# A change to a kernel

A Trainium2 kernel in raw Bass. Each change is traced through the code before it is run; then its result is given, and at the end why.

## The inputs

From the reference program:

~~~python
D_MODEL = 1024
BATCH = 1
SEQ = 256
DEPTH = 2
BLOCK = 128
EPS = 1e-6
NEG = -1e30
MLA_HEADS = 8
MLA_Q_RANK = 256
MLA_KV_RANK = 128
MLA_NOPE = 64
MLA_ROPE = 32
MLA_V = 64
MLA_WIDTH = MLA_HEADS * MLA_V
ROPE_THETA = 10000.0
SWA_HEADS = 8
SWA_KV_HEADS = 2
SWA_GROUP = SWA_HEADS // SWA_KV_HEADS
SWA_HEAD_DIM = 64
SWA_WINDOW = 128
SWA_WIDTH = SWA_HEADS * SWA_HEAD_DIM
SWA_KV_WIDTH = SWA_KV_HEADS * SWA_HEAD_DIM
DIFF_HEADS = 4
DIFF_HEAD_DIM = 64
DIFF_WIDTH = DIFF_HEADS * 2 * DIFF_HEAD_DIM
REL_BUCKETS = 32
REL_MAX_DIST = 128
REL_HEADS = SWA_HEADS + DIFF_HEADS
N_BRANCH = 3
IN_SPLITS = (MLA_Q_RANK, MLA_KV_RANK, MLA_ROPE, MLA_WIDTH,
             SWA_WIDTH, SWA_KV_WIDTH, SWA_KV_WIDTH, SWA_WIDTH,
             DIFF_WIDTH, DIFF_WIDTH, DIFF_WIDTH, DIFF_WIDTH,
             N_BRANCH * D_MODEL)
IN_COLS = sum(IN_SPLITS)
N_EVEN = (DEPTH + 1) // 2
N_ODD = DEPTH // 2
LRU_WIDTH = D_MODEL // 2
LRU_BLOCKS = 8
LRU_BLOCK = LRU_WIDTH // LRU_BLOCKS
TOP_K = 2
def setup_inputs(seed=0):
    out = dict(first_inputs(seed))
    for name, value in second_inputs(seed + 1).items():
        if name != "x":
            out[name + "_2"] = value
    return out
def setup_inputs(seed=0):
    import zlib
    import numpy as np
    out = dict(_drawn_inputs(seed))
    spreads = {}
    factors = {'g_q': 4.65,
     'sink': 8.0,
     'norm_mix_2': 2.936,
     'norm_ffn_2': 2.77,
     'norm_final_2': 8.11,
     'ev_ga_b_2': 8.0,
     'ev_gx_b_2': 8.0,
     'ev_f_b_2': 15.131,
     'od_gate_b_2': 5.156,
     'od_head_norm_2': 4.667}
    for name, (base, spread) in spreads.items():
        noise = np.random.default_rng([zlib.crc32(name.encode()), seed]).standard_normal(out[name].shape)
        drawn = base * np.exp(spread * noise) if base else spread * noise
        out[name] = __import__('jax').numpy.asarray(drawn.astype(out[name].dtype))
    for name, factor in factors.items():
        out[name] = (out[name] * factor).astype(out[name].dtype)
    return out
~~~

## The kernel

This version passes the check below. Parts that the changes do not touch are left out, as marked.

~~~python
from contextlib import ExitStack
import numpy as np
import concourse.bass as bass
from concourse import mybir
F32 = mybir.dt.float32
F32R = mybir.dt.float32r
I32 = mybir.dt.int32
U32 = mybir.dt.uint32
ALU = mybir.AluOpType
ACT = mybir.ActivationFunctionType
AX_X = mybir.AxisListType.X
P = 128
EPS = 1e-6
NEG = -1e30
HEAD = 64
ROPE = 32
# ... lines 17 to 47 left out
    before = (j < i)
# ... lines 49 to 56 left out
    def tick(self, sem, *step, by=1):
        self.counts[sem.name] = self.counts.get(sem.name, 0) + by
        self.counts[(sem.name, *step)] = self.counts[sem.name]
        return by
    def when(self, sem, *step):
        return self.known.get((sem.name, *step), 1)
def two_blocks(nc, A, C, out, known):
    _, S, D = A["x"].shape
    L = A["w_in"].shape[0]
    KD, NT = D // P, S // P
# ... lines 67 to 70 left out
    tick, when = ticks.tick, ticks.when
# ... lines 72 to 94 left out
    PIECE, PIECES = KD * P, 4
    with ExitStack() as over:
# ... lines 97 to 100 left out
        left_hi, left_lo = (sb("left_" + n, KD, S, dt=F32R, within=over) for n in ("hi", "lo"))
# ... lines 102 to 137 left out
    sq_flat = sb("sq", KD * S, within=dense)
    probs = split(sq_flat, 4, NT, S)
    sq = split(sq_flat, KD, S)
# ... lines 141 to 166 left out
    before, iota = mean[256], mean[128]
# ... lines 168 to 213 left out
    gq, gk, glog = place(4, S), place(4, S), place(4, S)
    gv = place(NT, 1024)
# ... lines 216 to 221 left out
    lr = place(S)
# ... lines 223 to 226 left out
    gz, go = place(8, S), place(8, S)
# ... lines 228 to 232 left out
    vec_at, rows = {}, []
# ... lines 234 to 245 left out
    def vec(name, i, n=1):
        a = vec_at[name] + i
        return vecs[:, a:a + n]
# ... lines 249 to 274 left out
    rtok = few(8)
# ... lines 276 to 285 left out
    psum_ready = sem("psum_ready")
    act_step, dve_step, ada_step = sem("act_step"), sem("dve_step"), sem("ada_step")
    weighted_step = sem("weighted_step")
    x_ready, h_ready, sq_ready, rstd_ready = sem("x_ready"), sem("h_ready"), sem("sq_ready"), sem("rstd_ready")
    upper_ready, lower_ready = sem("upper_ready"), sem("lower_ready")
    h_upper_ready, h_split = sem("h_upper_ready"), sem("h_split")
    left_hi_ready, left_ready = sem("left_hi_ready"), sem("left_ready")
    piece_hi_ready, piece_ready = sem("piece_hi_ready"), sem("piece_ready")
    lame_ready, root_ready = sem("lame_ready"), sem("root_ready")
    rstd_row = sem("rstd_row")
    vecs_ready, mod_ready, const_ready = sem("vecs_ready"), sem("mod_ready"), sem("const_ready")
    ada_ready, modsum_ready = sem("ada_ready"), sem("modsum_ready")
    scaled_rows = sem("scaled_rows")
    proj_ready, sum_turned, prob_scaled = sem("proj_ready"), sem("sum_turned"), sem("prob_scaled")
    tanh_ready, modrow_ready, c_in = sem("tanh_ready"), sem("modrow_ready"), sem("c_in")
    z_ready, cn_ready, rope_ready = sem("z_ready"), sem("cn_ready"), sem("rope_ready")
# ... lines 302 to 321 left out
    def item(key, src, shape=None, copies=None):
# ... lines 323 to 339 left out
    ADA_UNITS = [u for _, u in ADA_LATER.items()]
    ADA_SLOW = [u for _, u in ADA_SPREAD.items()]
# ... lines 342 to 349 left out
        if (key, l) in ADA_LATER:
# ... lines 351 to 359 left out
        for key, a, b in edges:
# ... lines 361 to 405 left out
    for n, key in enumerate(EVEN_IN):
# ... lines 407 to 417 left out
    for n, key in enumerate(ODD_IN):
# ... lines 419 to 429 left out
        for key in [(name, l) for name in names] + [("gcols", l, i) for i in range(12)] + \
# ... lines 431 to 435 left out
        key, j = uppers[n]
# ... lines 437 to 457 left out
        key, j = pieces[n]
# ... lines 459 to 463 left out
    def wrote(*key):
        tick(psum_ready, *key)
        return 1
    def psum(eng, *key):
        eng.wait_ge(psum_ready, when(psum_ready, *key))
        return bank[known.get(("bank", *key), 0)]
# ... lines 470 to 484 left out
    SCALE = {"a": float(HEAD + ROPE) ** -0.5, "b": HEAD ** -0.5, "c": HEAD ** -0.5, "f": HEAD ** -0.5}
# ... lines 486 to 562 left out
    def _(pe):
# ... lines 564 to 566 left out
        def claim(group, key, freed_by, *step):
            n = order[group][turn[group] % 4]
            turn[group] += 1
            if n in busy:
                pe.wait_ge(busy[n][0], busy[n][1])
            busy[n] = (freed_by, when(freed_by, *step))
            ticks.counts[("bank", *key)] = n
            return bank[n]
# ... lines 575 to 580 left out
        def chunk(key, group, freed_by, step, K, left, right, cols=S, rows=P, base=0, fresh=None):
            b = claim(group, key, freed_by, *step)
            for k in range(K):
                if fresh:
                    pe.wait_ge(h_ready, when(h_ready, *fresh, k))
                m = nc.tensor.matmul(b[base:base + rows, 0:cols], left(k), right(k), start=(k == 0), stop=(k == K - 1))
            m.then_inc(psum_ready, wrote(*key))
            return b
        def mean_square(key, n, scale, tile=sq, first=0, halfway=lambda: None):
# ... lines 590 to 601 left out
        def token_squares(key):
            b = claim("gemm", ("ms", *key), rstd_ready, *key)
            for k in range(KD):
                pe.wait_ge(sq_ready, when(sq_ready, *key, k))
                m = token_square(b, 0, sq, k, 1024, k == 0, k == KD - 1)
            m.then_inc(psum_ready, wrote("ms", *key))
        def spread(key, first, n, freed_by, *step, group="gemm"):
            pe.wait_ge(rstd_ready, when(rstd_ready, *key))
            b = claim(group, ("r", *key, first), freed_by, *step)
            for t in range(n):
                m = nc.tensor.matmul(b[:, P * t:P * t + P], rtok[:, first + t:first + t + 1].broadcast_to([P, P]), ident,
                                     start=True, stop=True)
            m.then_inc(psum_ready, wrote("r", *key, first))
        def keep_busy(n):
            b = order["attn"][turn["attn"] % 4]
            pe.wait_ge(*busy[b])
            for _ in range(n):
                nc.tensor.matmul(bank[b][:, 0:P], mean[1024], ident, start=True, stop=True)
        ms_bank = {}
        def mean_square_part(key, k, group):
            if k == 0:
                ms_bank[key] = claim(group, ("ms", *key), rstd_ready, *key)
            pe.wait_ge(sq_ready, when(sq_ready, *key, k))
            m = token_square(ms_bank[key], 0, sq, k, 1024, k == 0, k == KD - 1)
            if k == KD - 1:
                m.then_inc(psum_ready, wrote("ms", *key))
# ... lines 628 to 647 left out
                        upper_used[first[tile] + j] = ticks.counts["psum_ready"]
# ... lines 649 to 671 left out
        def project_piece(item_key, j, key, freed_by, fresh=None):
            w = take_piece(item_key, j, KD, P)
            b = claim("gemm", key, freed_by, *key)
            for k in range(KD):
                if fresh:
                    pe.wait_ge(left_ready, when(left_ready, *fresh, k))
                m = product(b[:, 0:S], [t[:, k] for t in w], (left_hi[:, k], left_lo[:, k]), k == 0, k == KD - 1)
            m.then_inc(psum_ready, wrote(*key))
            release_piece(item_key, j)
# ... lines 681 to 694 left out
        def modulation_rows(i):
            b = claim("attn", ("modrow", i), modrow_ready, i)
            for k in range(KD):
                if k % 4 == 0:
                    w = take("ada", 0, 2 * i + k // 4)
                group = slice(32 * (k % 4), 32 * (k % 4) + 32)
# ... lines 701 to 734 left out
        def scores(u):
# ... lines 736 to 738 left out
            pe.wait_ge(proj_ready, when(proj_ready, "kn", l, 3))
            pe.wait_ge(proj_ready, when(proj_ready, "krows", l))
# ... lines 741 to 744 left out
        def pair_scores(*pair):
            banks = [claim("attn", ("s", br, l, i), scored, br, l, i) for br, l, i, _ in pair]
            br, l = pair[0][0:2]
            pe.wait_ge(proj_ready, when(proj_ready, "kb" if br == "b" else "kc", l, 0 if br == "b" else 3))
# ... lines 749 to 765 left out
        def values(u):
# ... lines 767 to 769 left out
            pe.wait_ge(proj_ready, when(proj_ready, "vc", l, 1))
# ... lines 771 to 775 left out
        def pair_values(u, w):
# ... lines 777 to 779 left out
            pe.wait_ge(proj_ready, when(proj_ready, *(("va", l, 1) if br == "a" else ("vb", l))))
# ... lines 781 to 838 left out
        for l in range(L):
# ... lines 840 to 871 left out
            pe.wait_ge(proj_ready, when(proj_ready, "kr", l))
# ... lines 873 to 883 left out
            for m_ in range(2):
                pe.wait_ge(proj_ready, when(proj_ready, "qr", l, m_))
# ... lines 886 to 898 left out
            for name in ("zb", "qc", "kc", "vc", "zc"):
                for j in range(2):
# ... lines 901 to 906 left out
                    if name + "1" * j == "zb":
                        b = claim("gemm", ("vb", l), proj_ready, "vb", l)
                        pe.wait_ge(proj_ready, when(proj_ready, "vbt", l))
# ... lines 910 to 929 left out
            for i in range(4):
                pe.wait_ge(sq_ready, when(sq_ready, "sub", l, i, 0))
                m = token_square(b, 2 * i, subsq, i, 128, i == 0, True)
            m.then_inc(psum_ready, wrote("ms", "sub", l))
            for c in range(2, KD):
                branch_out("b", l, c)
                if c in (3, 4):
                    spread(("sub", l), 4 * (c - 3), 4, dve_step, "sub", l, 2 * (c - 3) + 1)
# ... lines 938 to 942 left out
            project(*rows_of[0:3], fresh=("y", l))
            for c in range(3, KD):
                project(rows_of[c])
                mean_square_part(("post", l), c - 3, "attn")
            for c in range(KD - 3, KD):
                mean_square_part(("post", l), c, "attn")
# ... lines 949 to 955 stand in the diff
                for b, (name, c, tile) in zip(banks, targets):
                    w = take_piece((tile,), c % 2, KD, P)
                    m = product(b[:, 0:S], [t[:, k] for t in w], (left_hi[:, k], left_lo[:, k]), k == 0, k == KD - 1)
# ... lines 959 to 965 stand in the diff
        for k in range(KD):
            if k == KD // 2:
                spread(("mix", 0), 0, NT, rstd_row, "mix", 0, group="attn")
            m = nc.tensor.matmul(b[:, 0:S], flogw[:, k], h[:, k], start=(k == 0), stop=(k == KD - 1))
        m.then_inc(psum_ready, wrote("flog"))
        def project_rows(name):
            for c in range(4):
                project_piece((name + "1" * (c // 2),), c % 2, (name, c), scaled_rows)
# ... lines 974 to 997 left out
        def fox_values(i):
# ... lines 999 to 1003 left out
            pe.wait_ge(proj_ready, when(proj_ready, "vf", i // 4))
# ... lines 1005 to 1022 left out
        pe.wait_ge(scaled_rows, when(scaled_rows, "kf", 3))
# ... lines 1024 to 1054 left out
        def up(i):
            for j in range(2):
                b = claim("gemm", ("up", i, j), hidden_ready, "scaled", i, j)
                for a, name in enumerate(("f1", "f3")):
                    w = take_piece((name, i), j, KD, P)
                    for k in range(KD):
                        if i == j == a == 0:
                            pe.wait_ge(left_ready, when(left_ready, "ffn", 0, k))
# ... lines 1063 to 1066 left out
                    if i == j == 0 and a == 0:
                        mean_square_part(("ffn", 0), KD - 1, "gemm")
                    elif i == j == 0:
                        spread(("ffn", 0), 0, NT, rstd_row, "ffn", 0)
        up(0)
        for i in range(NF):
            if i + 1 < NF:
                up(i + 1)
            for j in range(2):
                pe.wait_ge(hidden_ready, when(hidden_ready, "parts", i, j))
                down(i, j, i == NF - 1 and j == 1)
# ... lines 1078 to 1096 stand in the diff
                              lambda k: lr[0:16, :])
        for j in range(4):
            project_tokens_pieces(("gv" + str(j) * (j > 0),), ("gv", j), proj_ready)
        def turn_keys(p):
            pe.wait_ge(gla_dve, when(gla_dve, "kstate", 2 * p + 1))
            b = claim("gemm", ("kst", p), gla_act, "kst", p)
# ... lines 1103 to 1106 left out
        def chunk_scores(p):
            b = claim("gemm", ("gs", p), gscore_ready, p)
            for n in range(4):
                hd, tok = 2 * p + n // 2, slice(P * (n % 2), P * (n % 2) + P)
# ... lines 1111 to 1122 left out
        def head_outputs(hd):
            b = claim("attn", ("go", hd), gla_act, "o", hd)
            pe.wait_ge(gscore_ready, when(gscore_ready, hd // 2))
            for t in range(NT):
                for e in range(2):
                    at = S * e + P * t
                    nc.tensor.matmul(b[:, at:at + P], gv[:, t, S * hd + P * e:S * hd + P * e + P], gscore[:, hd, t],
                                     start=True, stop=False, skip_group_check=True)
                    for n in range(max(2 * t, 1), 2 * t + 2):
                        pe.wait_ge(gstate_ready, when(gstate_ready, hd // 2, n - 1))
                        tok = slice(S * e + 64 * n, S * e + 64 * n + 64)
                        m = nc.tensor.matmul(b[:, tok], gstate[:, n - 1, hd, P * e:P * e + P],
                                             qdec[:, hd, 64 * n:64 * n + 64], start=False, stop=True,
# ... lines 1136 to 1142 stand in the diff
        chunk_states(0)
        gate_piece(1)
        turn_keys(1)
        chunk_scores(1)
        head_outputs(0)
# ... lines 1148 to 1151 left out
        def head_squares(p):
            b = claim("gemm", ("ms", "gla", p), rstd_ready, "gla", p)
            for hd in (2 * p, 2 * p + 1):
                for e in range(2):
                    pe.wait_ge(sq_ready, when(sq_ready, "gla", hd, e))
                    m = token_square(b, 2 * (hd % 2), sq, 2 * hd + e, 256, hd % 2 == 0 and e == 0, e == 1)
# ... lines 1158 to 1170 left out
        def token_logits(c):
            if c == 0:
                logits.append(claim("attn", ("logitsT",), route_ready, "logits"))
            pe.wait_ge(weighted_step, when(weighted_step, "odout", c))
# ... lines 1175 to 1195 left out
        for g in range(2):
            pe.wait_ge(weighted_step, when(weighted_step, "odout", 4 * g + 3))
# ... lines 1198 to 1459 left out
    def _(act):
# ... lines 1461 to 1482 left out
        def squares(key, n, src, ready, behind=lambda k: None):
# ... lines 1484 to 1487 left out
        def two(s, *key):
            tick(s, *key[:-1], key[-1])
            tick(s, *key[:-1], key[-1] + 1)
            return 2
        def pair_squares(key, src, ready):
            for c in range(0, KD, 2):
                act.wait_ge(*ready(c + 1))
                nc.scalar.activation(sq[:, c:c + 2], src[:, c:c + 2], ACT.Square).then_inc(sq_ready, two(sq_ready, *key, c))
        def piece_upper(n):
            if n >= len(pieces):
                return
            i = where[pieces[n][0]]
            act.wait_ge(slot_loaded[i % RING], loaded_at[i])
            if n >= PIECES:
                act.wait_ge(psum_ready, piece_used[n - PIECES])
            src = piece_source(n)
            nc.scalar.activation(piece_tiles(n, *src.shape[1:])[0], src, ACT.Copy)\
                .then_inc(piece_hi_ready, tick(piece_hi_ready, n))
# ... lines 1506 to 1519 left out
        def row_root(*key, slot):
            b = psum(act, "r", *key, 0)
            nc.scalar.activation(rstd[:, slot], b[:, 0:S], ACT.Copy).then_inc(rstd_row, tick(rstd_row, *key))
        def pair_uppers(key):
            for c in range(0, KD, 2):
                act.wait_ge(h_ready, when(h_ready, *key, c + 1))
                nc.scalar.activation(left_hi[:, c:c + 2], h[:, c:c + 2], ACT.Copy)\
                    .then_inc(left_hi_ready, two(left_hi_ready, *key, c))
# ... lines 1528 to 1537 left out
        def copy_out(key, dst, n=S):
            b = psum(act, *key)
            nc.scalar.activation(dst, b[0:dst.shape[0], 0:n], ACT.Copy).then_inc(proj_ready, tick(proj_ready, *key))
        def half_tanh(key, dst):
            b = psum(act, *key)
            nc.scalar.activation(dst, b[:, 0:S], ACT.Tanh, scale=0.5).then_inc(tanh_ready, tick(tanh_ready, *key))
        def exps(u):
# ... lines 1545 to 1548 left out
            for t in range(NT):
                s = src[:, S * t:S * t + S] if br == "a" else sbias[:, n % 2, t]
                m = nc.scalar.activation(probs[:, n % 4, t], s, ACT.Exp, bias=nmx[:, n % 4, t:t + 1],
                                         scale=SCALE["a"] if br == "a" else 1.0, accum_out=den[:, n % 4, t:t + 1])
# ... lines 1553 to 1574 left out
        def squared_out(u):
            br, l, i, _ = u
            if br == "c":
                b = psum(act, "o", br, l, i)
                nc.scalar.activation(subsq[:, i // 2], b[:, 0:S], ACT.Square)\
                    .then_inc(sq_ready, tick(sq_ready, "sub", l, i // 2, 0))
                nc.scalar.activation(o["c"][:, i // 2], b[:, 0:S], ACT.Copy)\
                    .then_inc(oc_ready, tick(oc_ready, "sq", l, i // 2))
# ... lines 1583 to 1602 left out
        def upper_rows(br, l):
            act.wait_ge(o_ready, when(o_ready, "b", l, 7))
            nc.scalar.activation(o_parts(br)[0], o[br], ACT.Copy).then_inc(o_upper_ready, tick(o_upper_ready, br, l))
        for l in range(L):
# ... lines 1607 to 1611 left out
            else:
                token_root("pre", l)
                for k in range(KD):
                    act.wait_ge(h_ready, when(h_ready, "pre", l, k))
                    nc.scalar.activation(h_hi(k), h[:, k], ACT.Identity, bias=mod[:, k:k + 1])\
                        .then_inc(h_upper_ready, tick(h_upper_ready, "pre", l, k))
            if l == 0:
                def rows_upper(c):
                    act.wait_ge(h_ready, when(h_ready, "pre", l, c + 1))
                    nc.scalar.activation(h_hi(c, 2), h[:, c:c + 2], ACT.Copy)\
                        .then_inc(h_upper_ready, two(h_upper_ready, "pre", l, c))
# ... lines 1623 to 1637 left out
            for c, key in enumerate((("cq", l, 0), ("cq", l, 1), ("ckv", l, 0))):
                b = psum(act, *key)
                name = ("q", l, c) if c < 2 else ("kv", l, 0)
                nc.scalar.activation(sq[:, c], b[:, 0:S], ACT.Square).then_inc(sq_ready, tick(sq_ready, *name))
# ... lines 1642 to 1659 left out
            def reversed_rows(name, c, dst):
                b = psum(act, name, l, c)
                nc.scalar.activation(split(dst, NT, P), split(b[:, 0:S], NT, P)[:, :, ::-1], ACT.Copy)\
                    .then_inc(proj_ready, tick(proj_ready, name, l, c))
            for c in range(4):
                reversed_rows("qb", c, qb[:, c])
            def two_heads(name, c, dst):
                b = psum(act, name, l, c)
                nc.scalar.activation(dst(2 * c)[0:HEAD], b[0:HEAD, 0:S], ACT.Copy)
                nc.scalar.activation(dst(2 * c + 1)[0:HEAD], b[HEAD:P, 0:S], ACT.Copy)\
                    .then_inc(proj_ready, tick(proj_ready, name, l, c))
# ... lines 1671 to 1691 left out
            if l == 0:
                modulation(0, 4)
                act.wait_ge(lru_dve, when(lru_dve, "lam_abs"))
                nc.scalar.activation(lru_p, lru_p, ACT.Exp, scale=-1.0).then_inc(lru_act, tick(lru_act, "lam"))
# ... lines 1696 to 1706 left out
            for j in range(2):
                b = psum(act, "vc", l, j)
                nc.scalar.activation(vc[:, :, 256 * j:256 * j + 256], b.rearrange("p (t n) -> p t n", t=NT), ACT.Copy)\
                    .then_inc(proj_ready, tick(proj_ready, "vc", l, j))
# ... lines 1711 to 1713 left out
            every = krope[HEAD:HEAD + ROPE].unsqueeze(1).broadcast_to([ROPE, 4, S])
            nc.scalar.activation(kn[HEAD:HEAD + ROPE], every, ACT.Copy)
            nc.scalar.activation(gates[HEAD:HEAD + ROPE, 20:24], every, ACT.Copy)\
                .then_inc(proj_ready, tick(proj_ready, "krows", l))
# ... lines 1718 to 1728 left out
            for c in range(KD):
                act.wait_ge(y_ready, when(y_ready, "sum", l, c))
                nc.scalar.activation(h_hi(c), gates[:, c], ACT.Copy).then_inc(h_upper_ready, tick(h_upper_ready, "y", l, c))
            act.wait_ge(mod_ready, when(mod_ready, "gpost", l))
            for c in range(KD):
                b = psum(act, "out", l, c)
                nc.scalar.activation(sq[:, c], b[:, 0:S], ACT.Square, scale=0.5)\
                    .then_inc(sq_ready, tick(sq_ready, "post", l, c))
# ... lines 1737 to 1744 left out
        for c in range(0, KD, 2):
            act.wait_ge(x_ready, when(x_ready, "l", L - 1, c + 1))
            nc.scalar.activation(sq[:, c:c + 2], x[:, c:c + 2], ACT.Square).then_inc(sq_ready, two(sq_ready, "mix", 0, c))
            act.wait_ge(weighted_step, when(weighted_step, "l", L - 1, c + 1))
            nc.scalar.activation(left_hi[:, c:c + 2], h[:, c:c + 2], ACT.Copy)\
                .then_inc(left_hi_ready, two(left_hi_ready, "mix", 0, c))
# ... lines 1751 to 1753 left out
        act.wait_ge(psum_ready, when(psum_ready, "ms", "mix", 0))
# ... lines 1755 to 1765 left out
        def lru_gate(g, c):
            b = psum(act, "lru", g, c)
            nc.scalar.activation((rg, ig)[g][:, c], b[:, 0:S], ACT.Tanh, scale=0.5,
                                 bias=halfb[:, 4 * g + c:4 * g + c + 1]).then_inc(lru_act, tick(lru_act, "gate", g, c))
# ... lines 1770 to 1772 left out
        nc.scalar.activation(tmp[:, 0], tmp[:, 0], ACT.Exp, scale=-1.0).then_inc(lru_act, tick(lru_act, "fexp"))
# ... lines 1774 to 1786 left out
        nc.scalar.activation(ug, rg, ACT.Tanh).then_inc(lru_act, tick(lru_act, "tanh"))
# ... lines 1788 to 1793 left out
        nc.scalar.activation(ug, ug, ACT.Sqrt, scale=-1.0).then_inc(lru_act, tick(lru_act, "root"))
# ... lines 1795 to 1811 left out
        def fox_v(j):
            b = psum(act, "vf", j)
            for t in range(NT):
                m = nc.scalar.activation(vf[:, t, 256 * j:256 * j + 256], b[:, 256 * t:256 * t + 256], ACT.Copy,
                                         scale=rtok[:, t:t + 1])
            m.then_inc(proj_ready, tick(proj_ready, "vf", j))
# ... lines 1818 to 1834 left out
        def row_upper(k):
            left_upper(("ffn", 0), k, h[:, k], weighted_step, when(weighted_step, "evout", k), into=row_hi)
            piece_upper(EVOUT + k + PIECES)
        squares(("ffn", 0), KD, x, lambda k: (x_ready, when(x_ready, "evout", k)), behind=row_upper)
        token_root("ffn", 0)
        row_root("ffn", 0, slot=0)
        GQ0 = piece_no[("gq",), 0]
        for p in range(UP, GQ0):
            (name, *i), j = pieces[p]
            if name == "f3":
                n = 2 * i[0] + j
                act.wait_ge(hidden_ready, when(hidden_ready, "scaled", i[0], j))
                nc.scalar.activation(silu[:, n % 4], silu[:, n % 4], ACT.Silu).then_inc(silu_ready, tick(silu_ready, "ffn", n))
# ... lines 1848 to 1872 stand in the diff
            act.wait_ge(gla_dve, when(gla_dve, "b", hd))
            nc.scalar.activation(qdec[:, hd], glog[:, hd], ACT.Exp).then_inc(gla_act, tick(gla_act, "eb", hd))
            nc.scalar.activation(kintra[:, hd], glog[:, hd], ACT.Exp, scale=-1.0)\
                .then_inc(gla_act, tick(gla_act, "enb", hd))
            nc.scalar.activation(decay[:, hd], glog[:, hd, 63:256:64], ACT.Exp).then_inc(gla_act, tick(gla_act, "decay", hd))
            for n in range(CHUNKS):
                nc.scalar.activation(kstate[:, hd, 64 * n:64 * n + 64], glog[:, hd, 64 * n:64 * n + 64], ACT.Exp,
                                     scale=-1.0, bias=glog[:, hd, 64 * n + 63:64 * n + 64])\
                    .then_inc(gla_act, tick(gla_act, "es", hd))
        key_row("gq", 0)
        key_row("gq", 1)
        for c in range(4):
            b = psum(act, "glog", c)
            nc.scalar.activation(glog[:, c], b[:, 0:S], ACT.Identity, bias=vec("od_gate_b_2", c))\
                .then_inc(gla_act, tick(gla_act, "glog", c))
        act.wait_ge(gla_dve, when(gla_dve, "abs"))
        nc.scalar.activation(kintra, kintra, ACT.Exp, scale=-1.0).then_inc(gla_act, tick(gla_act, "exp"))
        key_row("gq", 2)
        act.wait_ge(gla_dve, when(gla_dve, "one"))
        nc.scalar.activation(kintra, kintra, ACT.Ln).then_inc(gla_act, tick(gla_act, "ln"))
        key_row("gq", 3)
        key_row("gk", 0)
        for hd in range(4):
            head_decays(hd)
            if hd < 3:
                key_row("gk", hd + 1)
        for j in range(4):
            values_out(j)
        def keys_out(p):
            b = psum(act, "kst", p)
# ... lines 1903 to 1909 stand in the diff
            m = nc.scalar.activation(sq[:, 2 * hd:2 * hd + 2].rearrange("p a b -> p (a b)"), b, ACT.Square)
            for e in range(2):
                by = tick(sq_ready, "gla", hd, e)
            m.then_inc(sq_ready, 2)
            nc.scalar.activation(go[:, 2 * hd:2 * hd + 2].rearrange("p a b -> p (a b)"), b, ACT.Copy)\
# ... lines 1915 to 1952 left out
        act.wait_ge(rstd_ready, when(rstd_ready, "ffn", 1))
# ... lines 1954 to 1975 left out
        def rows_out(i, n, packed):
            act.wait_ge(item_products, at(item_products, i, "gather", n))
            b = split(bank[GB[n]], 4, P)
            if packed:
                return nc.scalar.activation(xe_light[:, 4 * n:4 * n + 4], b[:, :, 0:ROOM], ACT.Copy)
            return nc.scalar.activation(xe_hi[:, 4 * n:4 * n + 4], b, ACT.Copy)
        def expert_item(i, packed=False, after_light=False):
            for q, (w, blk, half) in enumerate(halves):
# ... lines 1984 to 1988 left out
                for step, n in after(q):
# ... lines 1990 to 2003 left out
                    elif step == "xe" and packed:
                        if n == 1:
                            rows_out(i, n, packed).then_inc(item_scalar, sum(tick(item_scalar, "xe", g) for g in range(2)))
                    elif step == "xe":
                        rows_out(i, n, packed).then_inc(item_scalar, tick(item_scalar, "xe", n))
# ... lines 2009 to 2051 left out
        nc.scalar.activation(slot_gate, eps, ACT.Copy, scale=0.0).then_inc(own_scalar, tick(own_scalar, "none"))
# ... lines 2053 to 2062 left out
        nc.scalar.activation(y_rows[:, 0:512], bank[4], ACT.Copy, scale=slot_gate).then_inc(last_scalar, tick(last_scalar, "y"))
# ... lines 2064 to 2071 left out
    def _(dve):
        V = nc.vector
# ... lines 2074 to 2087 left out
        def modulation_step(l, i, k):
            first_tile, second_tile = (where["ada", l, 2 * i + a] for a in range(2))
            if k == 0:
                group = ADA_SLOW if (l, i) in ADA_SLOW else ADA_UNITS
                n = group.index((l, i)) - (1 if group is ADA_SLOW else 2)
                if n >= 0:
                    dve.wait_ge(psum_ready, when(psum_ready, "mod", *group[n]))
# ... lines 2095 to 2121 left out
        for t in range(NT):
            for g in range(2):
                b = psum(dve, "xT", t, g)
                V.tensor_copy(x[:, 4 * g:4 * g + 4, P * t:P * t + P], b.rearrange("p (c n) -> p c n", n=P))\
                    .then_inc(x_ready, tick(x_ready, "in", t, g))
# ... lines 2127 to 2152 left out
        def inverse_tokens(*key, first=0, n=NT):
            dve.wait_ge(root_ready, when(root_ready, *key))
            V.reciprocal(rtok[:, first:first + n], rtok[:, first:first + n]).then_inc(rstd_ready, tick(rstd_ready, *key))
# ... lines 2156 to 2159 left out
        def two(s, *key):
            tick(s, *key[:-1], key[-1])
            tick(s, *key[:-1], key[-1] + 1)
            return 2
        def gate(name, dst, *key):
            dve.wait_ge(tanh_ready, when(tanh_ready, name, *key))
            V.scalar_tensor_tensor(dst, dst, 1.0, bank_of(name, *key)[:, 0:S], ALU.add, ALU.mult)\
                .then_inc(z_ready, tick(z_ready, name, *key))
        def piece_lower(n):
            if n >= len(pieces):
                return
            dve.wait_ge(piece_hi_ready, when(piece_hi_ready, n))
            src = piece_source(n)
            hi, lo = piece_tiles(n, *src.shape[1:])
            V.tensor_tensor(lo, src, hi.bitcast(F32), ALU.subtract).then_inc(piece_ready, tick(piece_ready, n))
            freed_at[where[pieces[n][0]]] = (piece_ready, ticks.counts["piece_ready"])
        def left_lower(key, k, src, into=(left_hi, left_lo)):
            dve.wait_ge(left_hi_ready, when(left_hi_ready, *key, k))
            V.tensor_tensor(into[1][:, k], src, into[0][:, k].bitcast(F32), ALU.subtract)\
                .then_inc(left_ready, tick(left_ready, *key, k))
        def weighted(weight, c, *ready):
            dve.wait_ge(x_ready, when(x_ready, *ready, c))
            V.tensor_scalar(h[:, c], x[:, c], weight, None, ALU.mult)\
                .then_inc(weighted_step, tick(weighted_step, *ready, c))
# ... lines 2184 to 2191 left out
        def pair_lower(key, c):
            pair = slice(c, c + 2)
            dve.wait_ge(left_hi_ready, when(left_hi_ready, *key, c + 1))
            V.tensor_tensor(left_lo[:, pair], h[:, pair], left_hi[:, pair].bitcast(F32), ALU.subtract)\
                .then_inc(left_ready, two(left_ready, *key, c))
# ... lines 2197 to 2290 left out
        def split_h(name, l, c, n=2):
# ... lines 2292 to 2294 left out
            m.then_inc(h_split, two(h_split, name, l, c) if n > 1 else tick(h_split, name, l, c))
# ... lines 2296 to 2312 left out
        for l in range(L):
            if l == 0:
# ... lines 2315 to 2319 left out
                def half_gain(a):
                    quarter = slice(4 * a, 4 * a + 4)
                    parts = [split(t, 2, 8)[:, :, quarter] for t in (mod[:, 0:16], modsum[:, 0:16], vec("b_ada", 0, 16))]
# ... lines 2323 to 2326 left out
                for a in range(2):
                    half_gain(a)
                    for k in range(4 * a, 4 * a + 4):
                        V.tensor_scalar(h[:, k], h[:, k], gain[:, k:k + 1], mod[:, k:k + 1], ALU.mult, ALU.add)\
                            .then_inc(h_ready, tick(h_ready, "pre", l, k))
# ... lines 2332 to 2339 left out
            else:
                for k in range(KD):
                    dve.wait_ge(x_ready, when(x_ready, "l", l - 1, k))
                    V.tensor_scalar(h[:, k], x[:, k], gain[:, k:k + 1], None, ALU.mult)\
                        .then_inc(weighted_step, tick(weighted_step))
# ... lines 2345 to 2347 left out
                dve.wait_ge(weighted_step, ticks.counts["weighted_step"])
                for c in range(0, KD + 2, 2):
                    if c < KD:
                        V.tensor_tensor(h[:, c:c + 2], h[:, c:c + 2], twice(r), ALU.mult).then_inc(h_ready, two(h_ready, "pre", l, c))
# ... lines 2352 to 2366 left out
            dve.wait_ge(proj_ready, when(proj_ready, "ckv", l, 0))
# ... lines 2368 to 2433 left out
            def sub_norm(c):
                r = spread_root("sub", l, first=4 * (c // 2))[:, S * (c % 2):S * (c % 2) + S]
                dve.wait_ge(oc_ready, when(oc_ready, "sq", l, c))
# ... lines 2437 to 2477 left out
            for c in range(0, KD + 2, 2):
                if c < KD:
                    V.tensor_tensor(yo[:, c:c + 2], yo[:, c:c + 2], twice(r), ALU.mult).then_inc(dve_step, tick(dve_step, "yo", l, c))
                if c > 0:
                    pair = slice(c - 2, c)
                    dve.wait_ge(dve_step, when(dve_step, "yo", l, c - 2))
                    V.tensor_tensor(x[:, pair], x[:, pair], yo[:, pair], ALU.add).then_inc(x_ready, two(x_ready, "l", l, c - 2))
                if l == L - 1:
                    after_sum(c - 2)
        def normed(key, parts=False, behind=lambda: None):
            inverse_tokens(*key)
            behind()
            r = spread_root(*key)[:, 0:S]
            dve.wait_ge(weighted_step, ticks.counts["weighted_step"])
            for c in range(0, KD + 2, 2):
                if c < KD:
                    V.tensor_tensor(h[:, c:c + 2], h[:, c:c + 2], twice(r), ALU.mult).then_inc(h_ready, two(h_ready, *key, c))
                if parts and c > 0:
                    pair = slice(c - 2, c)
                    dve.wait_ge(left_hi_ready, when(left_hi_ready, *key, c - 1))
                    V.tensor_tensor(left_lo[:, pair], h[:, pair], left_hi[:, pair].bitcast(F32), ALU.subtract)\
                        .then_inc(left_ready, two(left_ready, *key, c - 2))
        def residual(*key, weights, behind=lambda c: None, last=lambda c: None):
            for c in range(KD):
                b = psum(dve, *key, c)
                V.tensor_tensor(x[:, c], b[:, 0:S], x[:, c], ALU.add).then_inc(x_ready, tick(x_ready, *key, c))
                behind(c)
                weighted(weights(c), c, *key)
                last(c)
        inverse_tokens("mix", 0)
        piece_lower(PIECES)
# ... lines 2509 to 2518 stand in the diff
        for c in range(4):
            rows_out("xr", c, (every, conv[:, c, 3:3 + S]))
        piece_lower(1 + PIECES)
        b = psum(dve, "flog")
        V.tensor_tensor(clog, b[:, 0:S], rstd[:, 0], ALU.mult).then_inc(clog_ready, tick(clog_ready, "flog_rows"))
# ... lines 2524 to 2527 left out
        def convolve(c):
            dve.wait_ge(scaled_rows, when(scaled_rows, "xr", c))
            link(V.tensor_scalar(xc[:, c], conv[:, c, 0:S], vec("ev_conv_w_2", c), vec("ev_conv_b_2", c), ALU.mult, ALU.add))
            for j in range(1, 4):
                m = V.scalar_tensor_tensor(xc[:, c], conv[:, c, j:j + S], vec("ev_conv_w_2", 4 * j + c), xc[:, c],
# ... lines 2533 to 2553 left out
        for c in range(4):
            dve.wait_ge(lru_act, when(lru_act, "gate", 0, c))
            m = V.tensor_scalar(rg[:, c], rg[:, c], 1.0, nsp[:, c:c + 1], ALU.add, ALU.mult)
        m.then_inc(lru_dve, tick(lru_dve, "loga"))
        dve.wait_ge(lru_act, when(lru_act, "gate", 1, 3))
# ... lines 2559 to 2613 left out
        def row_lower(c):
            dve.wait_ge(weighted_step, when(weighted_step, "evout", c))
# ... lines 2616 to 2624 left out
        dve.wait_ge(rstd_row, when(rstd_row, "ffn", 0))
        GQ0 = piece_no[("gq",), 0]
        for p in range(UP, GQ0):
            (name, *i), j = pieces[p]
            if name == "f3":
# ... lines 2630 to 2633 left out
                dve.wait_ge(silu_ready, when(silu_ready, "ffn", n))
                V.tensor_tensor(hidden[:, n % 4], silu[:, n % 4], hidden[:, n % 4], ALU.mult)\
                    .then_inc(hidden_ready, tick(hidden_ready, "ffn", i, j))
                dve.wait_ge(hidden_ready, when(hidden_ready, "ffn", i, j))
# ... lines 2638 to 2640 left out
                V.tensor_tensor(hidden_lo[:, n % 4], hidden[:, n % 4], hidden_hi[:, n % 4].bitcast(F32), ALU.subtract)\
                    .then_inc(hidden_ready, tick(hidden_ready, "parts", i, j))
            if p < GQ0 - 2:
                piece_lower(p + PIECES)
        for n in range(4):
            dve.wait_ge(psum_ready, when(psum_ready, "sums", n))
# ... lines 2647 to 2662 stand in the diff
        dve.wait_ge(gla_act, when(gla_act, "ln"))
        link(V.scalar_tensor_tensor(kstate, glog, 0.0, kintra, ALU.min, ALU.subtract))
        link(V.tensor_scalar(kstate, kstate, 1.0 / 16.0, None, ALU.mult))
        dve.wait_ge(loaded_gla, when(loaded_gla, "all"))
# ... lines 2667 to 2678 stand in the diff
            if hd < 3:
                piece_lower(GQ + 5 + hd + PIECES)
        for n in range(8):
            piece_lower(GV + n + PIECES)
        def mask_scores(p):
            b = psum(dve, "gs", p)
            V.tensor_tensor(gscore[:, 2 * p:2 * p + 2].rearrange("p a b c -> p (a b) c"),
                            b.rearrange("p (a c) -> p a c", a=4), chunkmask.unsqueeze(1).broadcast_to([P, 4, P]), ALU.mult)\
                .then_inc(gscore_ready, tick(gscore_ready, p))
        def carry_states(p):
            for n in range(CHUNKS - 1):
                b = psum(dve, "gst", p, n)
                if n == 0:
                    m = V.tensor_copy(gstate[:, 0, 2 * p:2 * p + 2].rearrange("p a b -> p (a b)"), b)
                else:
                    dve.wait_ge(gstate_ready, when(gstate_ready, p, n - 1))
                    for e in range(2):
                        hd = 2 * p + e
# ... lines 2697 to 2704 stand in the diff
            dve.wait_ge(gla_act, when(gla_act, "o", hd))
            for e in range(2):
                c = 2 * hd + e
                m = V.scalar_tensor_tensor(go[:, c], go[:, c], vec("od_head_norm_2", c), r, ALU.mult, ALU.mult)
            m.then_inc(dve_step, tick(dve_step, "gla", hd))
            dve.wait_ge(dve_step, when(dve_step, "gla", hd))
        def head_gate(hd):
            for c in (2 * hd, 2 * hd + 1):
                dve.wait_ge(z_ready, when(z_ready, "gg", c))
# ... lines 2714 to 2737 stand in the diff
        V.memset(item_pos[:, :, NE:], -1.0).then_inc(item_vector, tick(item_vector, by=max(span(item_vector), 1)))
        V.memset(room, float(P))
        V.memset(item_expert[:, NE:].bitcast(I32), 0).then_inc(route_ready, tick(route_ready, "cleared"))
        def expert_lower(i, q):
            dve.wait_ge(item_scalar, at(item_scalar, i, "hi", q))
            V.tensor_tensor(low_slot(q), ring_slot(q), w_hi[q % HIS].bitcast(F32), ALU.subtract)\
                .then_inc(item_vector, tick(item_vector, "lo", q))
        residual("odout", weights=lambda c: vec("norm_ffn_2", 8 + c))
        inverse_tokens("ffn", 1)
        b = psum(dve, "logitsT")
        dve.wait_ge(rstd_ready, when(rstd_ready, "ffn", 1))
        for t in range(NT):
            V.tensor_scalar(route[:, t, 0:8], b[:, 8 * t:8 * t + 8], rtok[:, t:t + 1], None, ALU.mult)\
                .then_inc(route_ready, tick(route_ready, "logits"))
        dve.wait_ge(route_ready, when(route_ready, "logits"))
        top, ids, mix = route[:, 2:4], route[:, 6:8], route[:, 8:10]
# ... lines 2754 to 2888 left out
            V.tensor_tensor(a, bank[(0, 1, 2, 5)[r]], a, ALU.add).then_inc(sem, tick(sem, "add", r))
# ... lines 2890 to 2994 left out
    def _(pool_engine):
# ... lines 2996 to 3022 left out
        pool_engine.wait_ge(psum_ready, when(psum_ready, "ms", "mix", 0))
# ... lines 3024 to 3132 left out
~~~

## The check

Each version is built for the chip and then run in the instruction-level simulator with its race detector on. The run must end, and the outputs must be finite and agree with the reference within bounds. A version can fail by a data race, a semaphore race, a deadlock, NaN or inf, wrong values, a read of memory that it has not written, or a refusal by the build. The simulator fills memory that was never written with NaN and refuses most reads of bytes that still belong to an earlier tile.

## Change 1, to the kernel above

~~~diff
--- before.py
+++ after.py
@@ -949,7 +949,7 @@
             keep_busy(4)
             spread(("post", l), 0, NT, dve_step, "yo", l, KD - 2)
             keep_busy(12)
-        def project_weighted(key, *targets):
+        def project_weighted(key, *targets, squares="attn"):
             banks = [claim("gemm", (name, c), scaled_rows, name, c) for name, c, _ in targets]
             for k in range(KD):
                 pe.wait_ge(left_ready, when(left_ready, *key, k))
@@ -959,7 +959,7 @@
                     if k == KD - 1:
                         m.then_inc(psum_ready, wrote(name, c))
                         release_piece((tile,), c % 2)
-                mean_square_part(key, k, "attn")
+                mean_square_part(key, k, squares)
         project_weighted(("mix", 0), *(("xr", c, "xr" + "1" * (c // 2)) for c in range(4)))
         pe.wait_ge(flog_spread, when(flog_spread, "all"))
         b = claim("attn", ("flog",), clog_ready, "flog_rows")
@@ -1078,19 +1078,21 @@
                 release_piece(("f2", i), j)
         for n in range(4):
             busy[4 + n] = (x_ready, when(x_ready, "ffn", 2 * n + 1))
-        token_squares(("mix", 1))
-        keep_busy(6)
-        spread(("mix", 1), 0, NT, h_ready, "mix", 1, KD - 1)
-        keep_busy(6)
+        project_weighted(("mix", 1), ("gq", 0, "gq"), ("gq", 1, "gq"), squares="gemm")
         w = take("lr")
-        chunk(("lr",), "gemm", proj_ready, ("lr",), KD, lambda k: w[:, k], lambda k: h[:, k], rows=16, fresh=("mix", 1))
+        b = claim("attn", ("lr",), scaled_rows, "lr")
+        for k in range(KD):
+            if k == KD // 2:
+                spread(("mix", 1), 0, NT, rstd_row, "mix", 1, group="attn")
+            m = nc.tensor.matmul(b[0:16, 0:S], w[:, k], h[:, k], start=(k == 0), stop=(k == KD - 1))
+        m.then_inc(psum_ready, wrote("lr"))
         release("lr")
         for name in ("gq", "gk"):
             for c in range(4):
-                project_piece((name + "1" * (c // 2),), c % 2, (name, c), proj_ready,
-                              fresh=("mix", 1) if (name, c) == ("gq", 0) else None)
-                if (name, c) == ("gq", 1):
-                    pe.wait_ge(proj_ready, when(proj_ready, "lr"))
+                if (name, c) not in (("gq", 0), ("gq", 1)):
+                    project_piece((name + "1" * (c // 2),), c % 2, (name, c), scaled_rows)
+                if (name, c) == ("gq", 2):
+                    pe.wait_ge(scaled_rows, when(scaled_rows, "lr"))
                     pe.wait_ge(loaded_gla, when(loaded_gla, "all"))
                     for d in range(4):
                         chunk(("glog", d), "gemm", gla_act, ("glog", d), 1, lambda k: w2lr[0:16, P * d:P * d + P],
@@ -1136,7 +1138,7 @@
                                              skip_group_check=True)
             m.then_inc(psum_ready, wrote("go", hd))
         def gate_piece(c):
-            project_piece(("gg" + ["", "1", "2", "3"][c // 2],), c % 2, ("gg", c), z_ready)
+            project_piece(("gg" + ["", "1", "2", "3"][c // 2],), c % 2, ("gg", c), scaled_rows)
         turn_keys(0)
         chunk_scores(0)
         gate_piece(0)
@@ -1848,25 +1850,30 @@
             if p < GQ0 - 2:
                 piece_upper(p + PIECES)
         root_table()
-        pair_squares(("mix", 1), x, lambda k: (x_ready, when(x_ready, "ffn", k)))
+        for c in range(0, KD, 2):
+            act.wait_ge(x_ready, when(x_ready, "ffn", c + 1))
+            nc.scalar.activation(sq[:, c:c + 2], x[:, c:c + 2], ACT.Square).then_inc(sq_ready, two(sq_ready, "mix", 1, c))
+            act.wait_ge(weighted_step, when(weighted_step, "ffn", c + 1))
+            nc.scalar.activation(left_hi[:, c:c + 2], h[:, c:c + 2], ACT.Copy)\
+                .then_inc(left_hi_ready, two(left_hi_ready, "mix", 1, c))
+        piece_upper(GQ0 - 2 + PIECES)
         token_root("mix", 1)
-        pair_uppers(("mix", 1))
-        for n in (GQ0 - 2, GQ0 - 1):
-            piece_upper(n + PIECES)
+        row_root("mix", 1, slot=0)
+        piece_upper(GQ0 - 1 + PIECES)
         act.wait_ge(psum_ready, when(psum_ready, "ms", "mix", 1))
         fetch(loaded_gla, chunkmask, C["chunkmask"])
         fetch(loaded_gla, restart, C["restart"])
         fetch(loaded_gla, w2lr[0:16, :], A["od_gate_w2_2"][0])
         ticks.counts[("loaded_gla", "all")] = ticks.counts["loaded_gla"]
         GQ, GV, GG = (piece_no[(key,), 0] for key in ("gq", "gv", "gg"))
-        copy_out(("lr",), lr[0:16, :])
         def key_row(name, c):
-            copy_out((name, c), (gq if name == "gq" else gk)[:, c])
             piece_upper(GQ + 4 * (name == "gk") + c + PIECES)
         def values_out(j):
             b = psum(act, "gv", j)
-            nc.scalar.activation(gv[:, :, 256 * j:256 * j + 256], b.rearrange("p (t n) -> p t n", t=NT), ACT.Copy)\
-                .then_inc(proj_ready, tick(proj_ready, "gv", j))
+            for t in range(NT):
+                m = nc.scalar.activation(gv[:, t, 256 * j:256 * j + 256], b[:, 256 * t:256 * t + 256], ACT.Copy,
+                                         scale=rtok[:, t:t + 1])
+            m.then_inc(proj_ready, tick(proj_ready, "gv", j))
             for n in range(2):
                 piece_upper(GV + 2 * j + n + PIECES)
         def head_decays(hd):
@@ -1903,7 +1910,8 @@
             nc.scalar.activation(kstate_t[:, 2 * p:2 * p + 2].rearrange("p a b c -> p (a b c)"), b, ACT.Copy)\
                 .then_inc(gla_act, tick(gla_act, "kst", p))
         def gate_out(c):
-            half_tanh(("gg", c), gz[:, c])
+            act.wait_ge(scaled_rows, when(scaled_rows, "gg", c))
+            nc.scalar.activation(gz[:, c], h[:, c], ACT.Tanh, scale=0.5).then_inc(tanh_ready, tick(tanh_ready, "gg", c))
             piece_upper(GG + c + PIECES)
         def head_out(hd):
             b = psum(act, "go", hd)
@@ -2509,10 +2517,11 @@
         link(V.memset(conv[:, :, 0:3], 0.0))
         dve.wait_ge(rstd_row, when(rstd_row, "mix", 0))
         def rows_out(name, c, *dsts):
-            b = psum(dve, name, c)
+            key = (name,) if c is None else (name, c)
+            b = psum(dve, *key)
             for rows, dst in dsts:
                 m = V.tensor_tensor(dst, b[rows, 0:S], rstd[rows, 0], ALU.mult)
-            m.then_inc(scaled_rows, tick(scaled_rows, name, c))
+            m.then_inc(scaled_rows, tick(scaled_rows, *key))
         def head_rows_out(name, c, dst):
             rows_out(name, c, *((slice(HEAD * e, HEAD * e + HEAD), dst[HEAD * e:HEAD * e + HEAD, e, c]) for e in range(2)))
         every = slice(0, P)
@@ -2647,16 +2656,25 @@
             pair = slice(2 * n, 2 * n + 2)
             V.tensor_tensor(x[:, pair].rearrange("p a b -> p (a b)"), bank[4 + n], x[:, pair].rearrange("p a b -> p (a b)"),
                             ALU.add).then_inc(x_ready, two(x_ready, "ffn", 2 * n))
-        for c in range(KD):
-            weighted(vec("norm_mix_2", 8 + c), c, "ffn")
-        normed(("mix", 1), parts=True)
-        for n in (GQ0 - 2, GQ0 - 1):
-            piece_lower(n + PIECES)
+        for c in range(0, KD + 2, 2):
+            if c < KD:
+                for k in (c, c + 1):
+                    weighted(vec("norm_mix_2", 8 + k), k, "ffn")
+            if c > 0:
+                pair_lower(("mix", 1), c - 2)
+        piece_lower(GQ0 - 2 + PIECES)
+        inverse_tokens("mix", 1)
+        dve.wait_ge(rstd_row, when(rstd_row, "mix", 1))
+        rows_out("gq", 0, (every, gq[:, 0]))
+        rows_out("gq", 1, (every, gq[:, 1]))
+        piece_lower(GQ0 - 1 + PIECES)
+        rows_out("lr", None, (slice(0, 16), lr[0:16, :]))
         GQ, GV, GG = (piece_no[(key,), 0] for key in ("gq", "gv", "gg"))
         piece_lower(GQ + PIECES)
         piece_lower(GQ + 1 + PIECES)
         dve.wait_ge(gla_act, when(gla_act, "glog", 3))
         V.scalar_tensor_tensor(kintra, glog, -1.0, glog, ALU.mult, ALU.max).then_inc(gla_dve, tick(gla_dve, "abs"))
+        rows_out("gq", 2, (every, gq[:, 2]))
         dve.wait_ge(gla_act, when(gla_act, "exp"))
         V.tensor_scalar(kintra, kintra, 1.0, None, ALU.add).then_inc(gla_dve, tick(gla_dve, "one"))
         piece_lower(GQ + 2 + PIECES)
@@ -2667,12 +2685,16 @@
         for hd in range(4):
             V.tensor_tensor_scan(glog[:, hd], restart, kstate[:, hd], 0.0, ALU.mult, ALU.add)\
                 .then_inc(gla_dve, tick(gla_dve, "b", hd))
+        rows_out("gq", 3, (every, gq[:, 3]))
         piece_lower(GQ + 3 + PIECES)
+        rows_out("gk", 0, (every, gk[:, 0]))
         piece_lower(GQ + 4 + PIECES)
         for hd in range(4):
             dve.wait_ge(gla_act, when(gla_act, "es", hd))
             V.scalar_tensor_tensor(qdec[:, hd], gq[:, hd], float(P) ** -0.5, qdec[:, hd], ALU.mult, ALU.mult)
-            dve.wait_ge(proj_ready, when(proj_ready, "gk", hd))
+            if hd > 0:
+                rows_out("gk", hd, (every, gk[:, hd]))
+            dve.wait_ge(scaled_rows, when(scaled_rows, "gk", hd))
             V.tensor_tensor(kintra[:, hd], gk[:, hd], kintra[:, hd], ALU.mult)
             V.tensor_tensor(kstate[:, hd], gk[:, hd], kstate[:, hd], ALU.mult)\
                 .then_inc(gla_dve, tick(gla_dve, "kstate", hd))
@@ -2697,8 +2719,12 @@
                         m = V.scalar_tensor_tensor(gstate[:, n, hd], gstate[:, n - 1, hd], decay[:, hd, n:n + 1],
                                                    b[:, S * e:S * e + S], ALU.mult, ALU.add)
                 m.then_inc(gstate_ready, tick(gstate_ready, p, n))
+        def gate_rows(c):
+            rows_out("gg", c, (every, h[:, c]))
         def gated(c):
-            gate("gg", gz[:, c], c)
+            dve.wait_ge(tanh_ready, when(tanh_ready, "gg", c))
+            V.scalar_tensor_tensor(gz[:, c], gz[:, c], 1.0, h[:, c], ALU.add, ALU.mult)\
+                .then_inc(z_ready, tick(z_ready, "gg", c))
             piece_lower(GG + c + PIECES)
         def head_norm(hd):
             r = spread_root("gla", hd // 2, first=4 * (hd // 2))[:, S * (hd % 2):S * (hd % 2) + S]
@@ -2714,24 +2740,32 @@
                 V.scalar_tensor_tensor(go[:, c], go[:, c], 0.5, gz[:, c], ALU.mult, ALU.mult)\
                     .then_inc(go_ready, tick(go_ready, "y", c))
         mask_scores(0)
+        gate_rows(0)
+        carry_states(0)
         gated(0)
-        carry_states(0)
+        gate_rows(1)
+        mask_scores(1)
         gated(1)
-        mask_scores(1)
+        gate_rows(2)
+        carry_states(1)
         gated(2)
-        carry_states(1)
+        gate_rows(3)
         gated(3)
         inverse_tokens("gla", 0, n=4)
         for hd in range(2):
             head_norm(hd)
             head_gate(hd)
+        gate_rows(4)
+        gate_rows(5)
         gated(4)
         gated(5)
         inverse_tokens("gla", 1, first=4, n=4)
+        gate_rows(6)
         gated(6)
         head_norm(2)
         head_gate(2)
         head_norm(3)
+        gate_rows(7)
         gated(7)
         head_gate(3)
         V.memset(item_gate[:, :, NE:], 0.0)
~~~

### Trace

1. The hunks in order.
 - `project_weighted` takes a `squares` group, used by `mean_square_part`.
 - PE, second layer: `token_squares`, two `keep_busy` calls and a gemm `spread` go. `project_weighted(("mix", 1), ...)` on gq 0 and 1 comes in, with squares on gemm. An "lr" product on attn holds a `spread` on attn. The gq/gk loop now runs the `glog` chunks after gq 2, and those banks are freed by `scaled_rows`.
 - `gate_piece` is freed by `scaled_rows` instead of `z_ready`.
 - ACT: squares are interleaved with `left_hi` copies of `h`; `row_root("mix", 1, slot=0)` is added; the `lr` and `key_row` bank copies go; `values_out` scales by `rtok`.
 - ACT: `gate_out` reads `h` after `scaled_rows`.
 - DVE: `rows_out` accepts `c` of None.
 - DVE: `weighted`/`pair_lower` pairs, `inverse_tokens`, and `rows_out` of gq 0, gq 1, lr and gq 2.
 - DVE: `rows_out` of gq 3 and gk 0 to 3.
 - DVE: `gate_rows` writes `h`; `gated` reads `h`.
 - DVE: the final sequence of gates, masks and states is reordered.

2. Is left_hi, left_lo or `h` read by PE before it is written? DVE `weighted` writes `h[:, k]` and ticks `weighted_step`. ACT waits on "ffn", c + 1, copies the pair and adds 2 to `left_hi_ready`. `pair_lower` waits on `left_hi_ready` for c + 1 and adds 2 to `left_ready`. For c = 0, 2, 4, 6 the lowers run at loop values 2, 4, 6, 8, so chunks 0 to 7 are all covered. PE waits `left_ready` for each k. The "lr" product reads `h[:, k]` with no wait of its own, but PE has by then waited `left_ready` for k = 7, which sits behind ACT's wait on `weighted_step`. This closes.

3. Are the pieces there? The f-loop lowers `p + PIECES` for p up to GQ0 - 3, which ends at GQ0 + 1. Those are the two pieces of gq 0 and gq 1. GQ0 + 2 is raised by ACT before `token_root` and lowered by DVE right after the pairs, so gq 2 has its piece without needing any later DVE line.

4. The root chain. `mean_square_part` finishes at k = 7 and ACT runs `token_root`. DVE `inverse_tokens("mix", 1)` ticks `rstd_ready`. PE's `spread` at k = 4 of "lr" waits on that, and ACT `row_root` copies the row to `rstd[:, 0]` and ticks `rstd_row`. DVE waits for it before `rows_out("gq", 0, ...)`. In DVE order, the work before that wait needs only ACT and PE steps that precede it, so there is no cycle here. The old reader of slot 0, the "ffn", 0 scaling, ended before the "sums" products that start this section.

5. "lr": `rows_out("lr", None, ...)` forms the key `("lr",)`. `psum` then looks for `when(psum_ready, "lr")`, which `wrote("lr")` ticks. The multiply reads 16 rows of one PSUM bank and of `rstd` in SBUF, so it has a single PSUM tensor input, which is legal for VectorE. `scaled_rows` "lr" is ticked and PE waits on the same key.

6. Bank turns in group gemm, taking T as the count on entry and four banks to a turn (`order[group][turn[group] % 4]`):
 - T: `claim("gemm", ("gq", 0), ...)`, freed by `scaled_rows` gq 0.
 - T+1: gq 1, freed by `scaled_rows` gq 1.
 - T+2: `("ms", "mix", 1)`, claimed once at k = 0 because `squares="gemm"`, freed by `rstd_ready`.
 - "lr" and the spread take attn, so they do not count.
 - T+3: gq 2 through `project_piece`, freed by `scaled_rows` gq 2.
 - T+4 to T+7: glog 0, 1, 2, 3, each `chunk(("glog", d), "gemm", gla_act, ("glog", d), ...)`.

 The loop skips c = 0 and 1 and at c = 2 projects first, then runs the glog chunks, so no other gemm claim falls between.

7. What does each glog claim wait for? glog 0 takes the bank of gq 0, glog 1 that of gq 1 and glog 2 that of the squares. All three are freed by DVE lines that come early: `rows_out("gq", 0, ...)`, `rows_out("gq", 1, ...)` and `inverse_tokens`. glog 3, at T+7, takes the bank of T+3, which is gq 2. `claim` executes `pe.wait_ge(busy[n][0], busy[n][1])` with `scaled_rows` at the count of gq 2.

8. Who raises that count? Only `rows_out` ticks `scaled_rows` in this stretch, on DVE, in the order gq 0, gq 1, lr, gq 2. With V the count before, gq 0 gives V+1, gq 1 V+2, lr V+3 and gq 2 V+4. PE needs V+4. On DVE the order is `piece_lower(GQ + 1 + PIECES)`, then `dve.wait_ge(gla_act, when(gla_act, "glog", 3))`, then the "abs" instruction, and only then `rows_out("gq", 2, (every, gq[:, 2]))`.

9. Can "glog", 3 be ticked without PE? ACT ticks it after `b = psum(act, "glog", c)` for c = 3, which waits for `psum_ready` of glog 3. That is raised by the matmul following the blocked claim. The cycle is: PE's claim for glog 3 waits for DVE's gq 2 row; DVE waits for ACT's glog 3; ACT waits for PE's glog 3 product. DVE cannot pass its wait, since its queue is strict FIFO by the Trainium skill's TensorE page.

10. Could another drain free the bank? The former drain was ACT's `copy_out` in `key_row`, and the diff removes it; `key_row("gq", 2)` now only raises a piece. In the old order gq 2 came after the glog chunks, so no glog claim depended on it. The cycle stands on every schedule.

11. Remaining places. `values_out` reads `rtok[:, t:t + 1]` per token after ACT has waited on the spread, which is behind `inverse_tokens`. The gq 3 and gk rows come after the scan, while PE's gk 3 and later claims can wait for them. `gate_rows` overwrites `h` only after DVE waited on the "lr" product, so the last PE read of `h` is done. Whether ACT issues `gate_out(4)` or `gate_out(6)` ahead of the "gla" roots is in left-out lines, and nothing is concluded there.

12. Weighing. The data handoffs of steps 2 to 5 close. The cycle of steps 7 to 9 is met before any gate code and does not depend on timing. The forecast is that PE, ACT and DVE stop at the fourth glog bank and the run never ends.

Verdict before the run: it deadlocks (chance of passing: 3 in 100).

### Result

The version deadlocked.

~~~text
DeadlockException: Deadlock detected!
simulate(): machine quiescent with 18 timeline(s) still parked — deadlock:
  core 0 I-14484: parked on SemWait { wait: SyncWait { sync_type: semaphore, id: 118, ant_name: Some("psum_ready"), wait_mode: sem_ge_imm, wait_value: Some(503), wait_reg: None }, receive_overhead_ns: 8 }
  core 0 I-17781: parked on SemWait { wait: SyncWait { sync_type: semaphore, id: 173, ant_name: Some("gla_act"), wait_mode: sem_ge_imm, wait_value: Some(4), wait_reg: None }, receive_overhead_ns: 7 }
  core 0 I-19276: parked on SemWait { wait: SyncWait { sync_type: semaphore, id: 134, ant_name: Some("piece_ready"), wait_mode: sem_ge_imm, wait_value: Some(102), wait_reg: None }, receive_overhead_ns: 0 }
  core 0 I-19992: parked on SemWait { wait: SyncWait { sync_type: semaphore, id: 96, ant_name: Some("barrier_Pool_Activation_PE_DVE_SP_gather"), wait_mode: sem_ge_imm, wait_value: Some(4), wait_reg: None }, receive_overhead_ns: 8 }
[cut]
~~~

## Trying a fix

Steps 7 to 9 found it. `gla_act` at 4 is DVE's wait for glog 3 and `psum_ready` at 503 is likely ACT's; PE's line is in the cut part. Moving the gq 2 row ahead of DVE's wait frees the fourth glog bank.

~~~diff
--- before.py
+++ after.py
@@ -2673,7 +2673,7 @@
         piece_lower(GQ + PIECES)
         piece_lower(GQ + 1 + PIECES)
+        rows_out("gq", 2, (every, gq[:, 2]))
         dve.wait_ge(gla_act, when(gla_act, "glog", 3))
         V.scalar_tensor_tensor(kintra, glog, -1.0, glog, ALU.mult, ALU.max).then_inc(gla_dve, tick(gla_dve, "abs"))
-        rows_out("gq", 2, (every, gq[:, 2]))
         dve.wait_ge(gla_act, when(gla_act, "exp"))
         V.tensor_scalar(kintra, kintra, 1.0, None, ALU.add).then_inc(gla_dve, tick(gla_dve, "one"))
~~~

PE projects gq 2 before any glog claim, and its piece GQ + 2 is already lowered, so DVE can drain the bank before waiting for glog 3. The `scaled_rows` order stays gq 0, gq 1, lr, gq 2. Bank turns for gq 3 and gk also close. The remaining risk is the left-out ACT order of `gate_out(4)` and `gate_out(6)` against the "gla" roots, which the first deadlock could have hidden. Chance of passing: 74 in 100.

The patched version passed the check.

The run confirms that the gate order on ScalarE closes in the simulator, which the forecast left open (not run on a chip). The patch cures the fault. It gives up the place of the gq 2 row between "abs" and the wait for "exp", and "abs" now also stands behind that row on VectorE. By the code, projecting gq 2 after the glog chunks would break the cycle too, at the price of its overlap with the wait for "lr".

## Why change 1 failed

The deciding rule, from the code, is that a bank's drain must not wait on a later claim of that bank. Before the change ScalarE's `copy_out` drained the gq 0 and gq 1 banks before it copied glog, and gq 2 was projected only after the glog chunks. A chip would hang too, since the Trainium skill's TensorE page calls VectorE's queue strict FIFO (not run on a chip).

The trace in hindsight. The real cause was reached, in steps 6 to 9; step 9 decided it by closing the cycle. TensorE's parked wait is not among the lines shown, so that leg rests on the code, and the patched version, which moves only the gq 2 row, bears it out. Step 1 is false if read as written of the glog chunks, "those banks are freed by `scaled_rows`": the code gives `chunk(("glog", d), "gemm", gla_act, ("glog", d), ...)`, and `scaled_rows` frees the gq and gk banks. Step 7 still recounts correctly. Step 4's claim that the old reader of slot 0 had ended leans partly on left-out lines. Step 11 left the order of the later gates open; the patched version keeps those lines, so in the simulator they hold.

To carry over. When a bank's drain moves to another engine or place, or the claims change order, in a kernel with rotating banks, list the claims in order and check that the drain does not stand behind a wait on a product that needs that same bank or that follows the bank's next claim in TensorE's order.
